# A change to a kernel

A Trainium2 kernel in raw Bass. Each change is traced through the code before it is run; then its result is given, and at the end why.

## The inputs

From the reference program:

~~~python
D_MODEL = 1024
BATCH = 1
SEQ = 1024
DEPTH = 2
N_EVEN = (DEPTH + 1) // 2
N_ODD = DEPTH // 2
N_DIR = 2
EPS = 1e-6
CONV_W = 4
SSD_WIDTH = D_MODEL
SSD_HEADDIM = 64
SSD_HEADS = SSD_WIDTH // SSD_HEADDIM
SSD_GROUPS = 4
SSD_HPG = SSD_HEADS // SSD_GROUPS
SSD_STATE = 128
SSD_XBC = SSD_WIDTH + 2 * SSD_GROUPS * SSD_STATE
SSD_CHUNK = 64
LRU_WIDTH = D_MODEL
LRU_BLOCKS = 16
LRU_BLOCK = LRU_WIDTH // LRU_BLOCKS
LRU_C = 8.0
CONV_CH = SSD_XBC + LRU_WIDTH
EVEN_IN = CONV_CH + SSD_WIDTH + LRU_WIDTH + N_DIR * SSD_HEADS
EVEN_MIX = SSD_WIDTH + LRU_WIDTH
HGRN_WIDTH = D_MODEL
HGRN_HEADDIM = 128
HGRN_HEADS = HGRN_WIDTH // HGRN_HEADDIM
HGRN_CHUNK = 32
HGRN_SCALE = HGRN_HEADDIM ** -0.5
ODD_IN = 5 * HGRN_WIDTH
D_FF = 4 * D_MODEL
kernel_name = 'hybrid_ssd_rglru_hgrn2_encoder'
~~~

The reference program's inputs, by name, type and shape:

~~~text
x: float32 [1, 1024, 1024]
even_w_in: float32 [1, 1024, 5152]
even_conv_w: float32 [1, 4, 3072]
even_conv_b: float32 [1, 3072]
ssd_a_log: float32 [1, 2, 16]
ssd_dt_bias: float32 [1, 2, 16]
ssd_d: float32 [1, 16]
ssd_norm_w: float32 [1, 1024]
lru_w_a: float32 [1, 2, 16, 64, 64]
lru_b_a: float32 [1, 2, 1024]
lru_w_x: float32 [1, 2, 16, 64, 64]
lru_b_x: float32 [1, 2, 1024]
lru_lambda: float32 [1, 2, 1024]
even_w_out: float32 [1, 2048, 1024]
odd_w_in: float32 [1, 1024, 5120]
hgrn_lb_logits: float32 [2, 1024]
hgrn_norm_w: float32 [1, 1024]
odd_w_out: float32 [1, 1024, 1024]
norm_mix: float32 [2, 1024]
norm_mlp: float32 [2, 1024]
mlp_w1: float32 [2, 1024, 4096]
mlp_w2: float32 [2, 4096, 1024]
norm_final: float32 [1024]
~~~

## The kernel

This version passes the check below. Parts that the changes do not touch are left out, as marked.

~~~python
import numpy as np
from contextlib import ExitStack, contextmanager
import concourse.bass as bass
from concourse import mybir
F32 = mybir.dt.float32
U32 = mybir.dt.uint32
F32R = mybir.dt.float32r
ACT = mybir.ActivationFunctionType
ALU = mybir.AluOpType
P = 128
S = 1024
D = 1024
KT = D // P
# ... lines 14 to 29 left out
class Gemm:
# ... lines 31 to 42 left out
    def load_pair(self, sp, i, wait=True):
        for s in range(2):
            if wait:
                sp.wait_ge(self.w_ready[s], i)
            sp.dma_start(self.raw[s][:], self.w[2 * i + s]).then_inc(self.raw_full[s], 16)
    def load(self, sp, first, end):
        with sp.Fori(first + 1, min(end + 1, self.pairs)) as i:
            self.load_pair(sp, i)
    def split_pair(self, pool, i, wait=True):
        for s in range(2):
# ... lines 53 to 57 left out
            pool.tensor_tensor(hi, self.raw[s][:], self.zero[:, 0:1].to_broadcast([P, KT * P]), ALU.add)\
# ... lines 59 to 61 left out
    def split(self, pool, first, end):
        with pool.Fori(first + 1, min(end + 1, self.pairs)) as i:
# ... lines 64 to 79 left out
def setup_phase(nc, io, c, g, x, x_full):
    with phase(nc, "su") as (ctx, sb, sem):
# ... lines 82 to 93 left out
        def _(sp):
            g.load_pair(sp, 0, wait=False)
            for dst, src in loads:
                sp.dma_start(dst, src).then_inc(loaded, 16)
            for k in range(KT):
                sp.dma_start(x[:, k, :], io["xT"][:, k, :]).then_inc(x_full[k], 16)
# ... lines 100 to 115 left out
        def _(dve):
# ... lines 117 to 129 left out
            dve.tensor_scalar(c["oml"][:], c["lb_e"][:], 0.25, 0.25, ALU.mult, ALU.add)
            dve.tensor_scalar(c["noml"][:], c["lb_e"][:], -0.25, -0.25, ALU.mult, ALU.add)
            dve.tensor_scalar(c["lnb"][:], c["lb_e"][:], -0.25, 0.75, ALU.mult, ALU.add)
            dve.tensor_scalar(c["hg_gain"][:], c["hgrn_norm"][:], 0.5, None, ALU.mult)
class Softplus:
# ... lines 135 to 140 left out
    def dve(self, dve, a_done, v_done, a_count, n):
# ... lines 142 to 148 left out
        step(dve.tensor_scalar(s, e, 2.0, None, ALU.add))
# ... lines 150 to 153 left out
        for d in (15, 13, 11, 9, 7, 5, 3):
            step(dve.scalar_tensor_tensor(out=e, in0=e, scalar=1.0 / d, in1=q, op0=ALU.add, op1=ALU.mult))
        step(dve.scalar_tensor_tensor(out=e, in0=e, scalar=1.0, in1=s, op0=ALU.add, op1=ALU.mult))
        step(dve.tensor_scalar(s, self.z, self.sign, 0.0, ALU.mult, ALU.max))
        step(dve.scalar_tensor_tensor(out=self.out, in0=e, scalar=2.0, in1=s, op0=ALU.mult, op1=ALU.add))
# ... lines 159 to 161 left out
def lru_phase(nc, io, c, g, hi, lo, psum):
    with phase(nc, "lr") as (ctx, sb, sem):
# ... lines 164 to 183 left out
        def _(sp):
            def rest(i, b, s, pair):
                if not (isinstance(i, int) and i == KT - 1):
                    g.load_pair(sp, pair)
                else:
                    g.load_pair(sp, KT)
# ... lines 190 to 250 left out
        def _(dve):
# ... lines 252 to 256 left out
            def conv(i, b, s, pair):
                dve.wait_ge(tap0, i + 1)
                for k in range(1, 4):
                    if k > 1:
                        dve.wait_ge(taps, i * 3 + (k - 1))
                    dve.scalar_tensor_tensor(out=u[b][:], in0=up[:, k:k + S], scalar=c["conv_w"][:, bass.ds(i, 1), k],
                                             in1=u[b][:], op0=ALU.mult, op1=ALU.add).then_inc(taps, 1)
            def rest(i, b, s, pair):
                for d in range(2):
                    dve.wait_ge(decay, i * 6 + (3 * d + 3))
                    dve.scalar_tensor_tensor(out=th[d][:], in0=a2[d][:], scalar=1.0, in1=th[d][:],
                                             op0=ALU.add, op1=ALU.mult).then_inc(q_done, 1)
                    dve.scalar_tensor_tensor(out=tx[d][:], in0=tx[d][:], scalar=1.0, in1=u[b][:],
                                             op0=ALU.add, op1=ALU.mult).then_inc(step, 1)
                for d in range(2):
# ... lines 272 to 277 left out
                    dve.tensor_tensor_scan(h[d][:, t], a[d][:, t], tx[d][:, t], 0.0, ALU.mult, ALU.add)\
                       .then_inc(step, 1)
                dve.wait_ge(step, i * 7 + 6)
                dve.tensor_tensor(h[0][:], h[0][:], h[1][:], ALU.add).then_inc(step, 1)
# ... lines 282 to 286 left out
def conv_phase(nc, io, c, g, hi, lo, psum, dt_t):
    with phase(nc, "cv") as (ctx, sb, sem):
# ... lines 289 to 293 left out
        XZ, BC, BASE = PAIRS_XZ, PAIRS_BC, PAIRS_LRU
# ... lines 295 to 298 left out
        def _(sp):
            with sp.Fori(0, XZ) as n:
                g.load_pair(sp, n + (BASE + 1))
# ... lines 302 to 312 left out
            with sp.Fori(0, BC - 1) as i:
                g.load_pair(sp, i + (BASE + XZ + 1))
                store_bc(i)
            g.load_pair(sp, BASE + XZ + BC)
            store_bc(BC - 1)
            g.load_pair(sp, BASE + XZ + BC + 1)
# ... lines 319 to 349 left out
        def conv_taps(dve, s, m, idx):
            dve.wait_ge(tap0[s], m + 1)
            for k in range(1, 4):
                if k > 1:
                    dve.wait_ge(taps[s], m * 3 + k)
                dve.scalar_tensor_tensor(out=acc[s][:], in0=up[s][:, k:k + S],
                                         scalar=c["conv_w"][:, bass.ds(idx, 1), k], in1=acc[s][:],
                                         op0=ALU.mult, op1=ALU.add).then_inc(taps[s], 1)
# ... lines 358 to 446 left out
def ssd_back_states_phase(nc, io, co, hb, psum):
    with phase(nc, "bs") as (ctx, sb, sem):
# ... lines 449 to 458 left out
        def _(sp):
            def load(cc, q):
                sp.dma_start(bt[q][:], io["bt_d"][cc]).then_inc(full[q], 16)
                sp.dma_start(xs[q][:], io["xs_d"][cc]).then_inc(full[q], 16)
            for j in range(LAST):
                if j >= 4:
                    sp.wait_ge(s_done, j - 3)
                load(LAST - j, j % 4)
# ... lines 467 to 489 left out
        def _(dve):
            dve.memset(hb[:, LAST, :], 0.0).then_inc(h_done, 2)
            def step(j, q, i):
# ... lines 493 to 501 left out
                dve.tensor_tensor(half(new), psum[q][:], half(new), ALU.add).then_inc(h_done, 1)
            steps(dve, step)
def ssd_phase(nc, io, c, co, hb, u, psum):
    with phase(nc, "sd") as (ctx, sb, sem):
# ... lines 506 to 549 left out
        def _(sp):
            def load(i, m):
                h, c_ = m % 2, 2 * i + m // 2
                t = bass.ds(c_ * P, P)
                for dst, src in ((bc[m][:], io["b_d"][2 * h:2 * h + 2, :, t].rearrange("g p t -> p g t")),
                                 (cc_[m][:], io["c_d"][2 * h:2 * h + 2, :, t].rearrange("g p t -> p g t")),
                                 (xs[m][:], io["xs_d"][c_][:, h * CW:(h + 1) * CW]),
                                 (bt[m][:], io["bt_d"][c_][:, h * 256:(h + 1) * 256]),
                                 (z[m][:], io["z_d"][4 * h:4 * h + 4, :, t].rearrange("k p t -> p k t"))):
                    sp.dma_start(dst, src).then_inc(full[m], 16)
            for m in range(4):
                load(0, m)
            with sp.Fori(1, TURNS) as i:
                for m in range(4):
                    sp.wait_ge(u_ok[m % 2], 2 * i + m // 2)
                    load(i, m)
# ... lines 566 to 651 left out
        def _(dve):
# ... lines 653 to 680 left out
            def back_(i, m):
# ... lines 682 to 691 left out
                dve.tensor_tensor(y[h][:], y[h][:], y2[h][:], ALU.add).then_inc(dstep, 1)
                dve.wait_ge(dstep, n + 3)
                dve.tensor_tensor(hf[:, h, :], psum[3][:, 0, :], hf[:, h, :], ALU.add).then_inc(hf_ok[h], 1)
                dve.wait_ge(dstep, n + 4)
                dve.tensor_tensor(y[h][:], psum[1][:, 1, :], y[h][:], ALU.add).then_inc(dstep, 1)
                dve.wait_ge(dx_ok[h], c_ + 1)
                dve.wait_ge(dstep, n + 5)
                dve.tensor_tensor(y[h][:], y[h][:], dx[h][:], ALU.add).then_inc(y_ok[h], 1)
# ... lines 700 to 724 left out
def rsqrt_steps(dve, done, n, v, r, t, src, inv_n):
# ... lines 726 to 730 left out
    step(dve.tensor_scalar(v, src, inv_n, EPS, ALU.mult, ALU.add))
    step(dve.tensor_scalar(t.bitcast(I32), v.bitcast(I32), 1, None, ALU.arith_shift_right))
    step(dve.tensor_scalar(r.bitcast(I32), t.bitcast(I32), -1.0, MAGIC, ALU.mult, ALU.add))
    for _ in range(4):
        step(dve.tensor_tensor(t, r, r, ALU.mult))
        step(dve.scalar_tensor_tensor(out=t, in0=t, scalar=-0.5, in1=v, op0=ALU.mult, op1=ALU.mult))
        step(dve.scalar_tensor_tensor(out=r, in0=t, scalar=1.5, in1=r, op0=ALU.add, op1=ALU.mult))
# ... lines 738 to 762 left out
def norm_phase(nc, c, src, groups, gain, hi, lo, psum, tag, load=None):
    per = KT // groups
    with phase(nc, tag) as (ctx, sb, sem):
# ... lines 766 to 780 left out
        def _(act):
            for k in range(KT):
# ... lines 783 to 787 left out
                if load is not None:
                    act.wait_ge(load[k], 16)
# ... lines 790 to 814 left out
        def _(dve):
# ... lines 816 to 818 left out
            for k in range(KT):
                if k % per > 0:
# ... lines 821 to 823 left out
                    dve.tensor_tensor(h[k % 4][:], h[(k - 1) % 4][:], h[k % 4][:], ALU.add).then_inc(added, 1)
# ... lines 825 to 842 left out
def gla_phase(nc, io, c, g, first, hi, lo, acc, rstd, psum):
    with phase(nc, "gl") as (ctx, sb, sem):
# ... lines 845 to 874 left out
        def slot(i, b, j):
            return (5 * b + j) % 2, 5 * i + (first + (5 * b + j) // 2)
# ... lines 877 to 883 left out
        def _(sp):
            for dst, n in ((scan0, "scan0"), (masks[0], "m_f"), (masks[1], "m_b")):
                sp.dma_start(dst[:], io[n]).then_inc(const_full, 16)
            def turn(n, i, b, cur, prev, prev2):
                if cur:
                    for p_ in ((1, 2, 3) if b == 0 else (4, 5)):
                        g.load_pair(sp, 5 * i + (first + p_))
# ... lines 891 to 904 left out
        def _(pool):
            g.split(pool, first, first + 5 * TURNS)
# ... lines 907 to 1067 left out
        def _(dve):
# ... lines 1069 to 1077 left out
            def turn(n, i, b, cur, prev, prev2):
# ... lines 1079 to 1125 left out
                if cur:
                    hd = bass.ds(n, 1)
                    for d in range(2):
                        dve.wait_ge(lg, 2 * n + d + 1)
                        dve.tensor_scalar(kk[d][:], kk[d][:], c["noml"][:, hd], c["oml"][:, hd], ALU.mult, ALU.add)\
                           .then_inc(kdone, 1)
                        t_ = slice(None) if d == 0 else slice(None, None, -1)
                        dve.tensor_tensor_scan(gs[d][:, t_], scan0[:], gs[d][:, t_], 0.0, ALU.mult, ALU.add)\
                           .then_inc(fsum, 1)
                    for d in range(2):
                        dve.wait_ge(fsum, 2 * n + d + 1)
                        if prev:
                            dve.wait_ge(wsum, n * 2)
                        dve.tensor_copy(tot[d][:], gs[d][:, 31 if d == 0 else 0::32]).then_inc(totd, 1)
                    for d in range(2):
                        dve.wait_ge(totd, 2 * n + d + 1)
                        a_ = d
                        xv = blocks(gs[d][:])[:, :, a_, :]
                        dve.tensor_tensor(xv, xv, tot[d][:, a_::2].unsqueeze(2).to_broadcast([P, NCH, 32]), ALU.subtract)\
                           .then_inc(xdone, 1)
                        if prev:
                            dve.wait_ge(wexp, n * 2)
                        dve.tensor_tensor(ws[d][:], tot[d][:, 1:2 * NCH - 2:2], tot[d][:, 2::2], ALU.add).then_inc(wsum, 1)
                    if prev:
                        dve.wait_ge(gated, n)
                    take(2, q[:], SCALE)
                if prev:
                    dve.wait_ge(wbc, n * 2 - 1)
                    dve.wait_ge(kv_ok, (n - 1) * 8 + 4)
                    fl = lambda ap: ap.rearrange("p v c -> p (v c)")
                    dve.tensor_tensor_scan(fl(m[0][:]), fl(wb[:]), fl(m[0][:]), 0.0, ALU.mult, ALU.add).then_inc(m_ok, 1)
                    kv_read(1, 1, Y, 3)
                    kv_read(1, 0, X, 4)
                    dve.wait_ge(wbc, n * 2)
                    dve.wait_ge(kv_ok, n * 8)
                    dve.tensor_tensor_scan(fl(m[1][:])[:, ::-1], fl(wb[:])[:, ::-1], fl(m[1][:])[:, ::-1], 0.0,
                                           ALU.mult, ALU.add).then_inc(m_ok, 1)
                if cur:
                    if prev:
                        dve.wait_ge(tr, n * 3)
                    take(3, v[:])
                    for d in range(2):
                        dve.wait_ge(en, 2 * n + d + 1)
                        dve.wait_ge(kdone, 2 * n + d + 1)
                        dve.tensor_tensor(kh[d][:], kh[d][:], kk[d][:], ALU.mult).then_inc(kh_ok, 1)
                    s, pair = slot(i, b, 2)
                    dve.wait_ge(g.psum_free[s], pair + 2)
                    for d in range(2):
                        dve.wait_ge(ep, 2 * n + d + 1)
                        dve.tensor_tensor(qh[d][:], qh[d][:], q[:], ALU.mult).then_inc(qh_ok, 1)
                    if prev2:
                        dve.wait_ge(o_ok, n - 1)
                    take(4, gate[b][:])
                    dve.wait_ge(gth, n + 1)
                    dve.scalar_tensor_tensor(out=gate[b][:], in0=q[:], scalar=1.0, in1=gate[b][:],
                                             op0=ALU.add, op1=ALU.mult).then_inc(gated, 1)
            turns(dve, turn)
def tail_phase(nc, io, c, g, x, acc, rstd, x_src, y_src, last, other, halves, first, gain, next_gain, store, psum, tag):
    with phase(nc, tag) as (ctx, sb, sem):
        t = [sb(f"t{s}", [P, S]) for s in range(2)]
        sq = sb("sq", [P, S])
        rms, rms_next = (RmsParts(c, lambda n, shape: sb(n + e, shape), lambda n: sem(n + e), sq[:], psum[2], psum[3])
                         for e in ("", "2"))
        y_full = [sem(f"y_full{s}") for s in range(2)]
        x_full = [sem(f"x_full{b}") for b in range(2)]
        (y_hi, y_ready, x_hi, x_ready, sq_done, acc_done, rstd_done, squared, hid_hi, hid_ready, stored) = (
            sem(n) for n in ("y_hi", "y_ready", "x_hi", "x_ready", "sq_done", "acc_done", "rstd_done",
                             "squared", "hid_hi", "hid_ready", "stored"))
        BL = FF // D
        PR = KT // 2
        BASE = first + halves * PR
        PAIRS = BASE + BL * 2 * PR
        (n_hi, n_lo), (h_hi, h_lo) = other, last
        block = ctx.enter_context(nc.Block())
        def stage_pairs(eng, body, start=0):
            with eng.Fori(start, PR) as i:
                for s in range(2):
                    body(i, s)
        @block.sync
        def _(sp):
            for k in range(KT):
# ... lines 1207 to 1215 stand in the diff
                    sp.dma_start(store[:, k, :], x[:, k, :]).then_inc(stored, 16)
                sp.wait_ge(stored, 16 * KT)
        @block.gpsimd
        def _(pool):
            g.split(pool, first, PAIRS)
        @block.tensor
        def _(pe):
            def out_pair(base, hi, lo, k_wait):
                g.tile(pe, base, 0, hi, lo, k_wait)
                g.tile(pe, base, 1, hi, lo)
                stage_pairs(pe, lambda i, s: g.tile(pe, i + base, s, hi, lo), 1)
            if halves == 2:
                out_pair(first, n_hi, n_lo, None)
            out_pair(BASE - PR, h_hi, h_lo, lambda k: pe.wait_ge(y_ready, k + 1))
            def spread(k):
                if k == PR:
                    rms.pe_spread(pe)
            def stage2(b, i, s):
                wait = (lambda k: pe.wait_ge(hid_ready, b * KT + (k + 1))) if s == 0 else None
                g.tile(pe, b * (2 * PR) + (i + (BASE + PR)), s, h_hi, h_lo, wait)
            g.tile(pe, BASE, 0, n_hi, n_lo, lambda k: pe.wait_ge(x_ready, k + 1))
            pe.wait_ge(acc_done, KT + 1)
            rms.pe_sums(pe, acc)
            g.tile(pe, BASE, 1, n_hi, n_lo, spread)
            stage_pairs(pe, lambda i, s: g.tile(pe, i + BASE, s, n_hi, n_lo), 1)
            stage_pairs(pe, lambda i, s: stage2(0, i, s))
            with pe.Fori(1, BL) as b:
                stage_pairs(pe, lambda i, s: g.tile(pe, b * (2 * PR) + (i + BASE), s, n_hi, n_lo))
                stage_pairs(pe, lambda i, s: stage2(b, i, s))
            pe.wait_ge(acc_done, 2 * KT + 2)
            if next_gain is None:
                rms_next.pe_sums(pe, acc)
                rms_next.pe_spread(pe)
        @block.scalar
        def _(act):
            def load_x(tiles):
                for q in tiles:
                    act.dma_start(x[:, q, :], x_src[:, q, :]).then_inc(x_full[q // 2 > 0], 16)
            if halves == 2:
                load_x(range(KT))
            for k in range(KT):
                act.wait_ge(y_full[k % 2], 16 * (k // 2 + 1))
                act.activation(h_hi[:, k, :], t[k % 2][:], ACT.Copy).then_inc(y_hi, 1)
                if halves == 1 and k >= KT // 2:
                    load_x(range(2 * k - KT, 2 * k - KT + 2))
            def norm_parts(i, s, pair, sums, gain):
                act.wait_ge(g.psum_free[s], i + (pair + 2))
                act.wait_ge(acc_done, 2 * i + (s + sums))
                if gain is not None:
                    act.activation(at(n_hi, 2 * i + s), at(x, 2 * i + s), ACT.Copy,
                                   scale=gain[:, bass.ds(2 * i + s, 1)]).then_inc(x_hi, 1)
                act.activation(sq[:], at(x, 2 * i + s), ACT.Square).then_inc(sq_done, 1)
            def hidden(b, i, s):
                n = b * KT + (2 * i + (s + 1))
                act.wait_ge(g.psum_free[s], b * (2 * PR) + (i + (BASE + 2)))
                act.activation(t[s][:], t[s][:], ACT.Square).then_inc(squared, 1)
                act.wait_ge(squared, n)
                act.activation(at(h_hi, 2 * i + s), t[s][:], ACT.Copy).then_inc(hid_hi, 1)
            stage_pairs(act, lambda i, s: norm_parts(i, s, BASE - PR, 1, gain))
            act.wait_ge(rms.spread_done, 1)
            act.activation(half(rstd[:]), psum[3][:], ACT.Copy).then_inc(rstd_done, 1)
            with act.Fori(0, BL) as b:
                stage_pairs(act, lambda i, s: hidden(b, i, s))
            stage_pairs(act, lambda i, s: norm_parts(i, s, PAIRS - PR, KT + 2, next_gain))
            if next_gain is None:
                act.wait_ge(rms_next.spread_done, 1)
                act.activation(half(rstd[:]), psum[3][:], ACT.Copy).then_inc(rstd_done, 1)
# ... lines 1283 to 1294 stand in the diff
                   .then_inc(g.psum_free[s], 1)
            def norm_parts(i, s, pair, parts, squares, sums, gain):
                add(i + pair, i, s)
                if gain is not None:
                    dve.wait_ge(x_hi, 2 * i + (s + 1 + parts))
                    dve.scalar_tensor_tensor(out=at(n_lo, 2 * i + s), in0=at(x, 2 * i + s),
                                             scalar=gain[:, bass.ds(2 * i + s, 1)],
                                             in1=at(n_hi, 2 * i + s).bitcast(F32),
                                             op0=ALU.mult, op1=ALU.subtract).then_inc(x_ready, 1)
                dve.wait_ge(sq_done, 2 * i + (s + 1 + squares))
                dve.wait_ge(acc_done, 2 * i + (s + sums))
                dve.tensor_tensor(acc[:], acc[:], sq[:], ALU.add).then_inc(acc_done, 1)
            def hidden(b, i, s):
                n = b * KT + (2 * i + (s + 1))
                dve.wait_ge(g.tile_done[s], b * (2 * PR) + (i + (BASE + 1)))
                dve.scalar_tensor_tensor(out=half(t[s][:]), in0=psum[s][:], scalar=0.0, in1=half(rstd[:]),
                                         op0=ALU.max, op1=ALU.mult).then_inc(g.psum_free[s], 1)
                dve.wait_ge(hid_hi, n)
                dve.tensor_tensor(at(h_lo, 2 * i + s), t[s][:], at(h_hi, 2 * i + s).bitcast(F32), ALU.subtract)\
                   .then_inc(hid_ready, 1)
# ... lines 1315 to 1329 stand in the diff
            dve.wait_ge(rstd_done, 1)
            def stage2(b, i, s):
                add(b * (2 * PR) + (i + (BASE + PR)), i, s)
            with dve.Fori(0, BL - 1) as b:
                stage_pairs(dve, lambda i, s: hidden(b, i, s))
                stage_pairs(dve, lambda i, s: stage2(b, i, s))
            stage_pairs(dve, lambda i, s: hidden(BL - 1, i, s))
            stage_pairs(dve, lambda i, s: norm_parts(i, s, PAIRS - PR, KT, KT, KT + 2, next_gain))
            dve.wait_ge(acc_done, 2 * KT + 2)
            if next_gain is None:
                rms_next.dve_roots(dve)
def final_phase(nc, x, rstd, gain, store, tag):
    with phase(nc, tag) as (ctx, sb, sem):
        done, stored = sem("done"), sem("stored")
        block = ctx.enter_context(nc.Block())
        @block.vector
        def _(dve):
            for k in range(KT):
                dve.scalar_tensor_tensor(out=x[:, k, :], in0=x[:, k, :], scalar=gain[:, k:k + 1], in1=rstd[:],
                                         op0=ALU.mult, op1=ALU.mult).then_inc(done, 1)
        @block.sync
        def _(sp):
            for k in range(KT):
                sp.wait_ge(done, k + 1)
                sp.dma_start(store[:, k, :], x[:, k, :]).then_inc(stored, 16)
            sp.wait_ge(stored, 16 * KT)
def at(t, k):
    return t[:, bass.ds(k, 1), :].rearrange("p k n -> p (k n)")
P_EVEN_OUT = PAIRS_IN
P_ODD_IN = P_EVEN_OUT + KT + FF // P
P_ODD_OUT = P_ODD_IN + 5 * GH // 2
CONST = dict(
    gains=[P, 5, KT], conv_w=[P, 24, 4], conv_b=[P, 24], gate_b=[P, KT, 4], dt_bias=[2 * HEADS, 1], ssd_norm=[P, KT],
    hgrn_norm=[P, KT], d_skip=[P, HEADS], ones=[P, P], ident=[P, P],
    a_exp=[P, 2 * HEADS], lb_e=[P, KT], lb_d=[P, KT], lru_rate=[P, 2, KT], lru_rate2=[P, 2, KT], lru_rate_n=[P, 2, KT],
    gate_bh=[P, KT, 4], oml=[P, KT], noml=[P, KT], lnb=[P, KT], hg_gain=[P, KT], zero=[P, 1])
TRIANGLES = ("m_ui", "m_us", "m_li", "m_ls")
SCRATCH = dict(yb_d=[KT, P, S], hg_d=[KT, P, S], z_d=[KT, P, S], xs_d=[CH, P, D], b_d=[G, P, S], c_d=[G, P, S],
               bt_d=[CH, P, G * N_ST], x_d=[P, KT, S])
def encoder(nc, io):
    with ExitStack() as ctx:
        psum = [ctx.enter_context(nc.psum_tensor(f"ps{b}", [P, NH, HALF], F32)) for b in range(4)]
        io = dict(io, **{n: nc.dram_tensor(n, shape, F32).ap() for n, shape in SCRATCH.items()})
        keep = lambda stack, n, shape, dt=F32, **side: stack.enter_context(nc.sbuf_tensor(n, shape, dt, **side))
        pair = lambda stack, n: tuple(keep(stack, f"{n}_{part}", [P, KT, S], F32R) for part in ("hi", "lo"))
        c = {n: keep(ctx, f"c_{n}", shape) for n, shape in CONST.items()}
        gain = lambda n: c["gains"][:, n, :]
        _, sb, sem = ctx.enter_context(phase(nc, "g"))
        g = Gemm(c, sb, sem, psum[0:2], io["w"], io["w"].shape[0] // 2)
        with ExitStack() as at_right:
            with ExitStack() as ssd:
                c.update({n: keep(ssd, f"c_{n}", [P, P]) for n in TRIANGLES})
                dt_t = keep(ssd, "dt_t", [2 * HEADS, S])
                co = {n: keep(ssd, f"co_{n}", [P, CH, 2 * HEADS]) for n in ("dt", "da", "w", "e", "tot", "cw")}
                with ExitStack() as proj:
                    h = pair(proj, "h0")
                    with nc.sbuf_tensor("x0", [P, KT, S], F32) as x:
                        x_full = [sem(f"x_full{k}") for k in range(KT)]
                        setup_phase(nc, io, c, g, x, x_full)
                        norm_phase(nc, c, x, 1, gain(0), *h, psum, "na", load=x_full)
                    lru_phase(nc, io, c, g, *h, psum)
                    conv_phase(nc, io, c, g, *h, psum, dt_t)
                ssd_coef_phase(nc, c, dt_t, co, psum)
                with nc.sbuf_tensor("hb", [P, CH, D], F32) as hb:
                    u = keep(at_right, "u", [P, KT, S], side="right")
                    ssd_back_states_phase(nc, io, co, hb, psum)
                    ssd_phase(nc, io, c, co, hb, u, psum)
            h = pair(ctx, "h")
            norm_phase(nc, c, u, G, c["ssd_norm"], *h, psum, "nu")
        rstd, acc = (keep(ctx, n, [P, S], side="right") for n in ("rstd", "acc"))
        with ExitStack() as even:
            y = pair(even, "y0")
            x = keep(even, "x1", [P, KT, S])
            tail_phase(nc, io, c, g, x, acc, rstd, io["xT"], io["yb_d"], y, h, 2, P_EVEN_OUT, gain(1), gain(2), io["x_d"],
                       psum, "te")
        gla_phase(nc, io, c, g, P_ODD_IN, *h, acc, rstd, psum)
        y = pair(ctx, "y1")
        x = keep(ctx, "x2", [P, KT, S])
        tail_phase(nc, io, c, g, x, acc, rstd, io["x_d"], io["hg_d"], y, h, 1, P_ODD_OUT, gain(3), None, None, psum, "to")
        final_phase(nc, x, rstd, gain(4), io["out"], "fi")
# ... lines 1410 to 1468 left out
~~~

## The check

Each version is built for the chip and then run in the instruction-level simulator with its race detector on. The run must end, and the outputs must be finite and agree with the reference within bounds. A version can fail by a data race, a semaphore race, a deadlock, NaN or inf, wrong values, a read of memory that it has not written, or a refusal by the build. The simulator fills memory that was never written with NaN and refuses most reads of bytes that still belong to an earlier tile.

## Change 1, to the kernel above

~~~diff
--- before.py
+++ after.py
@@ -1207,9 +1207,9 @@
                 if k >= 2:
                     sp.wait_ge(y_ready, k - 1)
                 sp.dma_start(t[k % 2][:], y_src[k]).then_inc(y_full[k % 2], 16)
-                if k == 1:
-                    g.load_pair(sp, first + 1)
-            g.load(sp, first + 1, PAIRS)
+                if k == 1 or (halves == 2 and k % 2 == 1):
+                    g.load_pair(sp, first + 1 + k // 2)
+            g.load(sp, first + (PR if halves == 2 else 1), PAIRS)
             if next_gain is not None:
                 for k in range(KT):
                     sp.wait_ge(g.psum_free[k % 2], PAIRS - PR + k // 2 + 2)
@@ -1283,12 +1283,10 @@
         @block.vector
         def _(dve):
             dve.memset(acc[:], 0.0).then_inc(acc_done, 1)
-            for k in range(KT):
+            def split_y(k):
                 dve.wait_ge(y_hi, k + 1)
                 dve.tensor_tensor(h_lo[:, k, :], t[k % 2][:], h_hi[:, k, :].bitcast(F32), ALU.subtract)\
                    .then_inc(y_ready, 1)
-            dve.wait_ge(y_ready, KT)
-            dve.wait_ge(x_full[0], 2 * 16)
             def add(pair, i, s):
                 dve.wait_ge(g.tile_done[s], pair + 1)
                 dve.tensor_tensor(half2(x, 2 * i + s), psum[s][:], half2(x, 2 * i + s), ALU.add)\
@@ -1315,15 +1313,23 @@
                 dve.wait_ge(hid_ready, n)
             def last_half(i, s):
                 norm_parts(i, s, BASE - PR, 0, 0, 1, gain)
-            def first_half(i, s):
-                add(i + first, i, s)
-            body = first_half if halves == 2 else last_half
-            for s in range(2):
-                body(0, s)
-            dve.wait_ge(x_full[1], (KT - 2) * 16)
-            stage_pairs(dve, body, 1)
             if halves == 2:
+                for k in range(KT):
+                    split_y(k)
+                    if k % 2 == 0 and k < 4:
+                        dve.wait_ge(x_full[k // 2], (2, KT - 2)[k // 2] * 16)
+                    add(first + k // 2, k // 2, k % 2)
+                dve.wait_ge(y_ready, KT)
                 stage_pairs(dve, last_half)
+            else:
+                for k in range(KT):
+                    split_y(k)
+                dve.wait_ge(y_ready, KT)
+                dve.wait_ge(x_full[0], 2 * 16)
+                for s in range(2):
+                    last_half(0, s)
+                dve.wait_ge(x_full[1], (KT - 2) * 16)
+                stage_pairs(dve, last_half, 1)
             dve.wait_ge(acc_done, KT + 1)
             rms.dve_roots(dve)
             dve.memset(acc[:], 0.0).then_inc(acc_done, 1)
~~~

### Trace

1. The diff, hunk by hunk.
   - SP: for `halves == 2` the pair loads move into the y loop at k = 1, 3, 5, 7, and the following `g.load` starts from `first + PR`. This touches `raw[s]`, `raw_full[s]` and `w_ready[s]`.
   - DVE: the y loop body becomes `split_y(k)`. The waits on `y_ready` KT and `x_full[0]` leave their old place.
   - DVE: for `halves == 2`, `split_y(k)` alternates with `add(first + k // 2, k // 2, k % 2)`, with x_full waits at k = 0 and 2, then `y_ready` KT, then `last_half`. The else branch handles `halves == 1`. It touches x, `psum[s]`, `t`, `h_lo`, `tile_done` and `psum_free`.

2. Which pairs are loaded? `load` runs `Fori(first + 1, min(end + 1, self.pairs))`. With `halves == 2`, k = 1, 3, 5, 7 give `first + 1 + k // 2` = first+1, first+2, first+3, first+4. Then `g.load(sp, first + PR, PAIRS)` with PR = 4 starts at first+5. There is no gap and no duplicate. With `halves == 1`, only k = 1 fires, for first+1, and the loop starts at first+2. Each `load_pair` keeps `wait_ge(self.w_ready[s], i)`, so the raw buffer is guarded as before. The arguments are Python ints, as setup's call has them.

3. Does every add consume the right tile? PE runs `out_pair(first, n_hi, n_lo, None)`: (first,0), (first,1), then (first+1,0), (first+1,1), up to (first+3,1). The DVE adds for k = 0..7 are (first,0), (first,1), (first+1,0), ..., (first+3,1). The x index 2*i+s is 2*(k//2)+k%2 = k. Order and rows match the old `first_half` calls. Each add waits `tile_done[s] >= pair + 1` and increments `psum_free[s]` once, giving 4 increments per s, as before.

4. Is x there before the add? For `halves == 2`, ACT issues `load_x(range(KT))` before its y loop. q = 0, 1 go to `x_full[0]`, total 32. q = 2..7 go to `x_full[1]`, total 96. At k = 0 the wait is `x_full[0] >= 2*16 = 32`, which covers rows 0 and 1. At k = 2, `k // 2` is 1 and the wait is (KT-2)*16 = 96, covering rows 2 to 7. Both counts are the complete totals, which the Trainium skill's DMA page requires before data can be taken as landed. Rows 4 to 7 need no further wait.

5. Can SP and DVE block each other? SP now stands inside `load_pair` between y DMAs, and DVE stands in `add` between splits. The bodies of `tile` and `split_pair` are partly left out. The printed counts suggest that splitting pair p may need tile (p-1,s) finished, and that tile (p,s) needs the add of (p-1,s). That stricter reading is used.
   - SP k = 1: DMA t[1], then load first+1, waiting for pair first to be split. The preceding weight phase leaves that pair split, since `split` here begins at first+1.
   - SP k = 2 waits `y_ready >= 1`. `split_y(0)` is DVE's first instruction after the memset.
   - DVE add k = 0 and 1 need tiles of pair first only, and t[1] is already issued.
   - SP k = 3 waits `y_ready >= 2`, issues t[1], then load first+2 needs the split of first+1, hence at most tiles of pair first. No DVE progress beyond adds already possible is required.
   - DVE add k = 2 needs tile (first+1,0), whose raw was issued at SP k = 1.
   - SP k = 4 waits `y_ready >= 3`, which `split_y(2)` gives before add k = 2.

6. The later trips.
   - SP k = 5 waits `y_ready >= 4`: `split_y(3)` follows add k = 2, which step 5 shows satisfiable. Its load first+3 needs the split of first+2, so tiles of first+1, whose PSUM was freed by adds 0 and 1. Raw first+2 was issued at k = 3.
   - DVE `split_y(4)` needs the t[0] load of SP k = 4, already issued. Add k = 4 needs tile (first+2,0), with raw from k = 3.
   - SP k = 6 needs `y_ready >= 5`: after add k = 3, satisfied by tile (first+1,1).
   - SP k = 7 needs `y_ready >= 6`: `split_y(5)` after add k = 4. The t[1] DMA precedes its load of first+4, which needs the split of first+3, hence tiles of first+2 and adds 2, 3.
   - DVE adds k = 6, 7 need first+3, loaded at SP k = 5. `split_y(7)` needs only the t[1] DMA issued before the load.
   Every wait points to earlier work, so no cycle is formed.

7. Could t be overwritten too early? `sp.wait_ge(y_ready, k - 1)` before t[k%2] means `split_y(k-2)` has completed. That split waited `y_hi`, so ACT's read is also finished. Only DVE's splits increment `y_ready`; adds increment `psum_free`. The count keeps its meaning under interleaving.

8. Do the inserted adds collide with split_y? `split_y` writes `h_lo[:, k, :]` of `last` (y0), reading t and `h_hi`. Add touches x and `psum[s]`. PE at that time reads `other` (h) and writes its PSUM tile; the same bank is closed by `tile_done[s]` before the read and `psum_free[s]` after. PE first reads y0 in the second `out_pair`, with `y_ready >= k + 1`.

9. Is the second add to x ordered after the first on DVE? `last_half(i, s)` calls add(BASE-PR+i), waiting `tile_done[s]` for a tile PE issues after the first-half tiles, which themselves depend on the DVE frees. This chain is unaltered. `dve.wait_ge(y_ready, KT)` still stands before `last_half`, and `acc_done` 1 is waited inside `norm_parts`.

10. Else branch: all splits, `y_ready` KT, `x_full[0]` 32, `last_half(0, s)` twice, `x_full[1]` 96, then pairs 1 to 3. This is the old sequence for `halves == 1`. ACT's `load_x` at k = 4..7 depends only on y_hi work that DVE serves before waiting on x.

11. Weighing. No operand is new in kind or shape, and no memory grows. The riskiest new element is SP holding back y DMAs behind `load_pair` while DVE holds back `y_ready` behind `tile_done`; the t DMA placed before each load and the loads running one pair ahead of the adds close it. The riskiest access, x rows 2 to 7, is closed by the 96 count at k = 2. The unseen Gemm waits leave a small doubt. The forecast is a pass.

Verdict before the run: it passes the check (chance of passing: 90 in 100).

### Result

The version passed the check.

## Why change 1 passed

A near version deadlocked:

~~~text
DeadlockException: Deadlock detected!
simulate(): machine quiescent with 14 timeline(s) still parked — deadlock:
  Core 0: PL waits for SP, SP waits for DVE, DVE waits for PE, PE waits for PL.
  The program has branches, so an instruction said to be still to come may never run.
  Core 0: PL is stuck at I-4248 (TensorTensor, kernel.py:58): g_w_raw_full0 (Sem100) is 368 and must be >= 384. SP I-4207 (DMACopy, kernel.py:47) would add 16, but comes 5 instructions after I-4194, where SP is stuck; 17 more instructions would add to it
~~~

From that version to this one:

~~~diff
--- before.py
+++ after.py
@@ -1208,7 +1208,7 @@
                     sp.wait_ge(y_ready, k - 1)
                 sp.dma_start(t[k % 2][:], y_src[k]).then_inc(y_full[k % 2], 16)
-                if k == 1:
-                    g.load_pair(sp, first + 1)
-            g.load(sp, first + 1, PAIRS)
+                if k == 1 or (halves == 2 and k % 2 == 1):
+                    g.load_pair(sp, first + 1 + k // 2)
+            g.load(sp, first + (PR if halves == 2 else 1), PAIRS)
             if next_gain is not None:
                 for k in range(KT):
~~~

The riskiest point is that DVE now places `add(first + k // 2, k // 2, k % 2)` between two `split_y` calls. `y_ready` therefore advances only as PE produces tiles, and PE needs weights that SP loads. SP in turn waits on `y_ready, k - 1` before each y DMA from k = 2 on.

The line that keeps this open is `if k == 1 or (halves == 2 and k % 2 == 1):` with `g.load_pair(sp, first + 1 + k // 2)`. It issues pairs first+1 to first+4 at k = 1, 3, 5 and 7. Pair first+2 goes out at k = 3, before SP needs `y_ready` >= 6.

The near version loads only first+1 inside the loop. By the code, `split_y(4)` brings `y_ready` to 5, so SP passes k = 6 and then waits at k = 7 for 6. That increment is `split_y(5)`, which stands after add k = 4, which needs tile (first+2, 0). Its weights come only from the `g.load` after the y loop.

The message shows this ring: PL waits for SP, SP for DVE, DVE for PE, PE for PL. `g_w_raw_full0` is 368, which is 23 loads, and the 24th is needed. That the missing load is pair first+2 is likely, since the value of `first` is not printed. The rule, that no wait may need an increment lying behind itself, comes from the code and the message.

The trace in hindsight. Steps 5 and 6 decided it: they follow SP, DVE and PE trip by trip, and step 6 states that `split_y(5)` follows add k = 4 and that raw first+2 was issued at k = 3, which is just what the near version lacks. Step 2's count of pairs, first+1 to first+4 and then from first+5, also holds. Step 5 rested on left-out lines of `tile` and `split_pair`, taking a stricter reading from the printed counts, and it inferred that pair first was already split. The pass settles the doubt about those waits for the simulator's run; a run on the chip is not run.

To carry over. When an engine's in-order loop is changed so that a step waits for a product of later weight loads, check that the loading queue can issue each load before its own next wait on that loop's semaphore, trip by trip to the last.
